# Two-layer block: gated linear recurrence, latent attention, and feed-forward layers

A Trainium2 kernel in raw Bass, and a series of changes to it. Each change is traced through the code, then its result is given.

The sync queue streams 360 weight chunks through the four slots of `raw`; ScalarE copies each chunk into `w_hi`, VectorE writes the remainder into `w_lo`, and TensorE multiplies from them. The counters `raw_in`, `w_hi_done`, `w_lo_done` and `chunk_used` order these four steps, chunk by chunk. Attention runs head pair by head pair as a software pipeline: a live call of `pair` projects one pair while earlier pairs go through transposes, scores, softmax and the value product. Scores sit in PSUM banks 4 and 5, probabilities in `probs` (a view of `utmp`), and row statistics in columns of `stats`. VectorE, ScalarE, GpSimd and TensorE hand these over through semaphores such as `s_mm`, `s_max`, `s_exp` and `p_done`, whose targets are functions of the pair index p.

## The inputs

The reference program's inputs, by name, type and shape:

~~~text
x: float32 [1, 256, 2048]
positions: int32 [1, 256]
norm_mix: float32 [2, 2048]
norm_ffn: float32 [2, 2048]
lru_w_in: float32 [1, 2048, 4096]
lru_b_in: float32 [1, 4096]
lru_conv_w: float32 [1, 4, 2048]
lru_conv_b: float32 [1, 2048]
lru_w_gate: float32 [1, 8, 256, 512]
lru_b_gate: float32 [1, 8, 512]
lru_lambda: float32 [1, 2048]
lru_w_out: float32 [1, 2048, 2048]
lru_b_out: float32 [1, 2048]
kv_norm_in: float32 [2048]
w_dkv: float32 [2048, 576]
kv_latent_norm: float32 [512]
w_ukv: float32 [512, 16, 256]
k_norm: float32 [192]
w_dq: float32 [1, 2048, 512]
q_latent_norm: float32 [1, 512]
w_uq: float32 [1, 512, 16, 192]
q_norm: float32 [1, 192]
w_o: float32 [1, 2048, 2048]
ffn_w_in: float32 [2, 2048, 11264]
ffn_w_out: float32 [2, 5632, 2048]
~~~

## The kernel

This version passes the check below. Parts that the changes do not touch are left out, as marked.

~~~python
from contextlib import ExitStack
import numpy as np
import concourse.bass as bass
from concourse import mybir
F32 = mybir.dt.float32
F32R = mybir.dt.float32r
I32 = mybir.dt.int32
ALU = mybir.AluOpType
ACT = mybir.ActivationFunctionType
AX = mybir.AxisListType
P = 128
SEQ = 256
NT = SEQ // P
D = 2048
KT = D // P
FF = 5632
W = 512
KC = 4
FB = FF // W
NB = D // W
HEADS, NOPE, ROPE, QK, VD = 16, 128, 64, 192, 128
PAIRS = HEADS // 2
KV_LORA = Q_LORA = 512
DKV = KV_LORA + ROPE
HALF = DKV // 2
LT = KV_LORA // P
EPS = 1e-6
SCALE = 1.0 / float(np.sqrt(QK))
NEG = -1e30
C_REC = 0
C_GATE = C_REC + 16
C_GEL = C_GATE + 4
C_LOUT = C_GEL + 16
C_UP0 = C_LOUT + 16
C_DOWN0 = C_UP0 + 8 * FB
C_DKV = C_DOWN0 + 4 * FB
C_DQ = C_DKV + 8
C_PAIR = C_DQ + 4
C_WO = C_PAIR + 2 * PAIRS
C_UP1 = C_WO + 16
C_DOWN1 = C_UP1 + 8 * FB
CHUNKS = C_DOWN1 + 4 * FB
DOWN_C = (C_LOUT, C_DOWN0, C_WO, C_DOWN1)
DOWN_G = (4, FB, 4, FB)
# ... lines 45 to 48 left out
ROWS_A = 90
B_IN, CONV_W, CONV_B = 0, 32, 96
ROWS_B = 112
B_GATE, LAM = 0, 32
ROWS_C = 48
def act_slot(g):
    return 4 * g if g < 2 else 8 + 4 * (g % 2)
TWO_PI = (6.28125, float(np.floor((2 * np.pi - 6.28125) * 2 ** 20) / 2 ** 20))
TWO_PI += (float(2 * np.pi - sum(TWO_PI)),)
PI_DOWN = 3.1415925
def build_program(nc, a, out):
    x, positions = a["x"], a["positions"]
    ctx = ExitStack()
    with ctx:
        def sb(name, shape, dt=F32, stack=ctx):
            return stack.enter_context(nc.sbuf_tensor(name, shape, dt))
        def sem(name):
            return ctx.enter_context(nc.semaphore(name))
# ... lines 67 to 82 left out
        with nc.sbuf_tensor("feat", [P, 4 * FB, SEQ], F32) as feat:
# ... lines 84 to 114 left out
        flat = feat[:, :, :].rearrange("p a b -> p (a b)")
        xn = flat[:, 0:NT * D].rearrange("p (t d) -> p t d", t=NT)
        ckr = flat[:, 0:NT * DKV].rearrange("p (t d) -> p t d", t=NT)
        cq = flat[:, 5 * SEQ:5 * SEQ + NT * Q_LORA].rearrange("p (t d) -> p t d", t=NT)
        gi = gtmp[:, :, :].rearrange("p t w -> p (t w)").rearrange("p (a b) -> p a b", a=4)
        probs = utmp[:, :, :].rearrange("p a b -> p (a b)")[:, 0:2 * 3 * P].rearrange("p (e k) -> p e k", e=2)
        sq = gtmp[:, :, :].rearrange("p t w -> p (t w)")[:, 0:NT * 2 * QK].rearrange("p (t e d) -> p t e d", t=NT, e=2)
        junk = utmp[:, :, :].rearrange("p a b -> p (a b)")[:, 0:2 * W].rearrange("p (t w) -> p t w", t=NT)
        ps = [ctx.enter_context(nc.psum_tensor(f"bank{i}", [P, W], F32)) for i in range(8)]
        SS_X, SS_D, SS_T, RS = 0, 2, 10, 12
        SS_C, RS_C, SS_Q, RS_Q, SS_KR = 20, 22, 24, 26, 28
        SS_K, RS_K, SS_QH, RS_QH = 30, 34, 38, 42
        NMX, PSUMS, RPS = 50, 54, 58
        SS_KR4, QK_EPS4, INV_QK4, WAIT_SLOT, POOL_SLOT = 64, 68, 72, 76, 77
        x_in = [sem(f"x_in{t}") for t in range(NT)]
        vec_in = sem("vec_in")
        vec_bc_in = sem("vec_bc_in")
        rope_in = sem("rope_in")
        bout_in = sem("bout_in")
        raw_in = [sem(f"raw_in{s}") for s in range(4)]
        w_hi_done = sem("w_hi_done")
        w_lo_done = sem("w_lo_done")
        chunk_used = sem("chunk_used")
        consts = sem("consts")
        cols_mm = sem("cols_mm")
# ... lines 140 to 239 left out
        def rope_loads():
            yield posi[:, :], positions[0].rearrange("(t p) -> p t", p=P)
            yield invf[:, :], a["inv_freq"][0:1, :].broadcast_to([P, 32])
            yield rope_g[:, 0, :], a["k_norm"][NOPE:QK].rearrange("(o d) -> o d", o=1).broadcast_to([P, ROPE])
            yield rope_g[:, 1, :], a["q_norm"][0:1, NOPE:QK].broadcast_to([P, ROPE])
        vec_loads, rope_in_loads = list(vector_loads()), list(rope_loads())
        VEC_A, VEC_ALL, ROPE_ALL = 16 * 9, 16 * len(vec_loads), 16 * len(rope_in_loads)
        @block.sync
        def _(sp_):
            for t in range(NT):
                sp_.dma_start(h[:, t, :], x[0, t * P:(t + 1) * P, :]).then_inc(x_in[t], 16)
            def load(m, s, src, dst=None):
                if not (isinstance(m, int) and m == 0):
                    sp_.wait_ge(w_lo_done, 4 * m + s - 3)
                sp_.dma_start(raw[:, s, :, :] if dst is None else dst, src).then_inc(raw_in[s], 16)
            def tile_rows(w, r, c, width=W):
                return w[r:r + KC * P, :].rearrange("(k p) n -> p k n", p=P)[:, :, bass.ds(c, width)]
            w_in = a["lru_w_in"][0]
            for s in range(4):
                load(0, s, tile_rows(w_in, s * KC * P, D))
            for dst, src in vec_loads[9:]:
                sp_.dma_start(dst, src, allow_slow_non_contiguous=True).then_inc(vec_bc_in, 16)
            with sp_.Fori(1, NB) as j:
                for s in range(4):
                    load(j + C_REC // 4, s, tile_rows(w_in, s * KC * P, j * W + D))
            gate_rows = a["lru_w_gate"][0].rearrange("n d e -> (n d) e")
            for s in range(4):
                load(C_GATE // 4, s, tile_rows(gate_rows, s * KC * P, 0))
            with sp_.Fori(0, NB) as j:
                for s in range(4):
                    load(j + C_GEL // 4, s, tile_rows(w_in, s * KC * P, j * W))
            def down(w, c0, groups):
                by_group = w.rearrange("(g k p) n -> p g k n", k=KC, p=P)
                with sp_.Fori(0, groups) as g:
                    for b in range(NB):
                        src = by_group[:, bass.ds(g, 1), :, b * W:(b + 1) * W]
                        load(g + c0 // 4, b, src.rearrange("p g k n -> p (g k) n"))
            def up(w, c0):
                with sp_.Fori(0, FB) as i:
                    for c in range(8):
                        col = i * W + (c // 4) * FF
                        load(2 * i + (c0 // 4 + c // 4), c % 4, tile_rows(w, (c % 4) * KC * P, col))
            down(a["lru_w_out"][0], C_LOUT, 4)
            up(a["ffn_w_in"][0], C_UP0)
            down(a["ffn_w_out"][0], C_DOWN0, FB)
            for j in range(8):
                src = a["w_dkv"][2 * j * P:(2 * j + 2) * P, :].rearrange("(k p) n -> p k n", p=P)
                dst = raw[:, j % 4, :, :].rearrange("p k n -> p (k n)")[:, 0:2 * DKV]
                load((C_DKV + j) // 4, j % 4, src, dst.rearrange("p (k n) -> p k n", k=2))
            for s in range(4):
                load(C_DQ // 4, s, tile_rows(a["w_dq"][0], s * KC * P, 0))
            w_ukv = a["w_ukv"].rearrange("c h d -> c (h d)")
            w_uq = a["w_uq"][0].rearrange("c h d -> c (h d)")
            with sp_.Fori(0, PAIRS // 2) as i:
                for u in range(2):
                    load(i + C_PAIR // 4, 2 * u, tile_rows(w_ukv, 0, i * (2 * W) + u * W))
                    dst = raw[:, 2 * u + 1, :, :].rearrange("p k n -> p (k n)")[:, 0:KC * 2 * QK]
                    load(i + C_PAIR // 4, 2 * u + 1, tile_rows(w_uq, 0, i * (4 * QK) + u * 2 * QK, 2 * QK),
                         dst.rearrange("p (k n) -> p k n", k=KC))
            down(a["w_o"][0], C_WO, 4)
            up(a["ffn_w_in"][1], C_UP1)
            down(a["ffn_w_out"][1], C_DOWN1, FB)
            out_v = out[0].rearrange("(t p) d -> p t d", p=P)
            for b in range(NB):
                sp_.wait_ge(h_done, 3 * NB + b + 1)
                sp_.dma_start(out_v[:, :, b * W:(b + 1) * W], h[:, :, b * W:(b + 1) * W]).then_inc(stored, 16)
            sp_.wait_ge(stored, 16 * NB)
        def col(row_tile, c):
            return cols[:, row_tile, c:c + 1]
        def stat(c, n=1):
            return stats[:, c:c + n]
        gain = {"x": G_MIX0, 0: G_FFN0, 1: G_KV, "mix": G_MIX1, 2: G_FFN1}
        def hT_psum(b, q):
            return ps[2 * b + q // 2][:, (q % 2) * SEQ:(q % 2 + 1) * SEQ]
        def xT_psum(b, q):
            return ps[4 + q][:, 0:SEQ]
        def lru_bank(idx, q):
            return ps[4 * (idx % 2) + q][:, 0:SEQ]
        def latent_psum(i, q):
            return ps[6 - 2 * i + q // 2][:, (q % 2) * SEQ:(q % 2 + 1) * SEQ]
        def kv_psum(t):
            return ps[t][:, :].rearrange("p (e d) -> p e d", e=2)
        def q_psum(t):
            return ps[2 + t][:, 0:2 * QK].rearrange("p (e d) -> p e d", e=2)
        def seen(t):
            return slice(0, P) if t == 0 else slice(P, 3 * P)
        def score_psum(e, t):
            return ps[4 + e][:, seen(t)]
        def prob(e, t):
            return probs[:, e, seen(t)]
        def mask_of(t):
            return mask[:, 0:P] if t == 0 else mask[:, P:3 * P]
        def gate_block_done(eng, n):
            if n % 2:
                eng.wait_ge(chunk_used, C_GATE + n // 2 + 1)
            else:
                eng.wait_ge(gate_half, n // 2 + 1)
        def source_ready(eng, d, g):
            if d == 0:
                eng.wait_ge(y_done, g + 1)
            elif d == 2:
                eng.wait_ge(o_done, 2 * g + 2)
            else:
                f0 = FB * (d // 2)
                eng.wait_ge(gT_act, g + (f0 + 1))
                eng.wait_ge(gT_dve, g + (f0 + 1))
        def chunk_size(n):
            if C_DKV <= n < C_DQ:
                return 2 * DKV
            return KC * 2 * QK if C_PAIR <= n < C_WO and n % 2 else KC * W
        def flat_chunk(buf, s, size):
            return buf[:, s, :, :].rearrange("p k n -> p (k n)")[:, 0:size]
        @block.scalar
        def _(act):
            A = nc.scalar
            def split(m, s, of_pair=False):
                if isinstance(m, int) and 4 * m + s >= CHUNKS:
                    return
                size = chunk_size(4 * m + s if isinstance(m, int) else s + (C_PAIR if of_pair else 0))
                act.wait_ge(raw_in[s], 16 * m + 16)
                if not (isinstance(m, int) and m == 0):
                    act.wait_ge(chunk_used, 4 * m + s - 3)
                A.activation(flat_chunk(w_hi, s, size), flat_chunk(raw, s, size), ACT.Copy).then_inc(w_hi_done, 1)
            def act_tiles(kind, b):
                if kind != "x":
                    act.wait_ge(hT_mm, kind * NB + b + 1)
                for q in range(4):
                    k = 4 * b + q
                    if kind == "x":
                        act.wait_ge(xT_mm, k + 1)
                    A.activation(act_hi[:, k, :], xT_psum(b, q) if kind == "x" else hT_psum(b, q), ACT.Copy,
                                 scale=col(0, gain[kind] + k)).then_inc(act_hi_done, 1)
                    if kind == 1 and q % 2:
                        A.activation(feat[:, k - 1:k + 1, :].rearrange("p a b -> p (a b)"), ps[2 * b + q // 2][:, :],
# ... lines 374 to 382 left out
            def stationary(d, g, slot):
                source_ready(act, d, g)
                if not isinstance(g, int) or g >= 4:
                    act.wait_ge(chunk_used, 4 * g + (DOWN_C[d] - 4))
                elif d == 2:
                    act.wait_ge(chunk_used, DOWN_C[d] - (g == 0))
                else:
                    act.wait_ge(chunk_used, DOWN_C[d] - 3 + g)
                A.activation(act_hi[:, slot:slot + 4, :], feat[:, bass.ds(4 * g, 4), :], ACT.Copy).then_inc(st_hi, 1)
            def gT_out(i, n):
                act.wait_ge(gT_mm, n)
                A.activation(feat[:, bass.ds(4 * i, 2), :], ps[4][:, :].rearrange("p (a b) -> p a b", a=2),
                             ACT.Copy).then_inc(gT_act, 1)
            def down(d):
                def group(g, slot_next, last=False):
                    for b in range(NB):
                        if b == 0 and isinstance(g, int) and g == 0 and d in (1, 3):
# ... lines 400 to 443 left out
            def first_split(kk):
                act.wait_ge(raw_in[0], 16)
                A.activation(w_hi[:, 0, kk, :], raw[:, 0, kk, :],
                             ACT.Copy).then_inc(w_hi_done if kk == KC - 1 else w0_hi, 1)
            def first_tile(k):
                act.wait_ge(xT_mm, k + 1)
                A.activation(act_hi[:, k, :], xT_psum(0, k), ACT.Copy,
                             scale=col(0, gain["x"] + k)).then_inc(act_hi_done, 1)
            first_split(0)
            first_split(1)
# ... lines 454 to 459 left out
            first_tile(3)
            A.activation(xn[:, 1, W:2 * W], h[:, 1, W:2 * W], ACT.Copy, scale=stat(RS + 1)).then_inc(xn_act, 1)
            for b in range(1, 4):
                split(0, b)
                if b == 1:
                    A.activation(xn[:, 1, 2 * W:D], h[:, 1, 2 * W:D], ACT.Copy, scale=stat(RS + 1)).then_inc(xn_act, 1)
                act_tiles("x", b)
            def rec_hi_block(n):
                act.wait_ge(conv_done, n // 2 + 1)
                if n == 0:
                    act.wait_ge(rope_done, 1)
                    act.wait_ge(decay_done, 1)
                if n >= 4:
                    gate_block_done(act, n - 4)
                A.activation(rec_split[:, n % 4, 0, :, :], feat[:, 2 * n:2 * n + 2, :], ACT.Copy).then_inc(rec_hi, 1)
            for n in range(C_REC, C_GATE):
                j = n // 4
                if n == 5:
                    act.wait_ge(lam_done, 1)
                    A.activation(sp[:, 1, :], sp[:, 0, :], ACT.Exp, scale=-1.0).then_inc(lam_exp, 1)
                if n == 5:
                    act.wait_ge(angles_done, 1)
                    A.activation(ang[:, 5, :, :], ang[:, 2, :, :], ACT.Sin)
                    A.activation(ang[:, 6, :, :], ang[:, 2, :, :], ACT.Sin, scale=-1.0)
                    A.activation(ang[:, 7, :, :], ang[:, 4, :, :], ACT.Sin).then_inc(sin_done, 1)
                if n % 4 == 3:
                    act.wait_ge(chunk_used, n + 1)
                    act.wait_ge(cols_done, 3)
                    if j:
                        act.wait_ge(conv_done, j)
                    for q in range(4):
                        A.activation(utmp[:, q, 3:3 + SEQ], lru_bank(j, q), ACT.Identity,
                                     bias=col(1, B_IN + KT + 4 * j + q)).then_inc(act_hi_done, 1)
                if n in (7, 11):
                    rec_hi_block(n // 4 * 2 - 2)
                    rec_hi_block(n // 4 * 2 - 1)
                split((n + 4) // 4, n % 4)
            for c in range(4):
                for n in (2 * c, 2 * c + 1):
# ... lines 499 to 501 left out
                    for q in range(4):
                        dst = feat[:, 16 + 2 * n + q, :] if q < 2 else gi[:, 2 * (n % 2) + q - 2, :]
                        A.activation(dst, lru_bank(4 + n, q), ACT.Sigmoid,
                                     bias=col(2, B_GATE + 4 * n + q)).then_inc(act_hi_done, 1)
                    if n + 4 < 8:
                        rec_hi_block(n + 4)
                split((C_GATE + c + 4) // 4, c)
            def decay_tiles(k0):
# ... lines 510 to 515 left out
                for k in range(k0, k0 + 4):
                    A.activation(feat[:, 32 + k % 8, :], feat[:, 16 + k, :], ACT.Exp,
                                 scale=decay[:, 0, k:k + 1]).then_inc(a_done, 1)
                act.wait_ge(a_done, k0 + 4)
                if k0:
                    act.wait_ge(z_done, k0 // 4)
                A.activation(feat[:, 40:44, :], feat[:, 32 + k0 % 8:36 + k0 % 8, :], ACT.Square)
                for k in range(k0, k0 + 4):
                    A.activation(feat[:, 16 + k, :], feat[:, 16 + k, :], ACT.Tanh,
                                 scale=decay[:, 1, k:k + 1]).then_inc(tanh_done, 1)
            def sqrt_batch(bt):
                act.wait_ge(z_done, 2 * (bt + 1))
                s8 = feat[:, 16 + 8 * bt:24 + 8 * bt, :]
                A.activation(s8, s8, ACT.Sqrt).then_inc(sqrt_done, 1)
            for s in range(16):
                n = C_GEL + s
                if s % 4 == 3:
# ... lines 533 to 538 left out
                    for q in range(4):
                        A.activation(gi[:, q, :], lru_bank(12 + j, q), ACT.Gelu_apprx_tanh,
                                     bias=col(1, B_IN + 4 * j + q)).then_inc(act_hi_done, 1)
                if s == 12:
                    stationary(0, 0, act_slot(0))
# ... lines 544 to 551 left out
            for j in range(8):
                if j == 0:
                    act_tiles(1, 3)
                    act.wait_ge(hT_copied, 8)
                    act.wait_ge(act_lo_done, LO0[1] + 16)
                act.wait_ge(chunk_used, C_DKV + j + 1)
                for k in (2 * j, 2 * j + 1):
                    A.activation(act_hi[:, k, :], feat[:, k, :], ACT.Copy,
                                 scale=col(0, G_MIX1 + k)).then_inc(act_hi_done, 1)
                if j == 7:
                    act.wait_ge(rstd_done, 2)
                    act.wait_ge(act_lo_done, LO0["mix"] + 16)
                    for t in range(NT):
                        for hf in range(2):
                            A.activation(ckr[:, t, hf * HALF:(hf + 1) * HALF], ps[2 * hf + t][:, 0:HALF], ACT.Copy,
                                         scale=stat(RS + 4 + t)).then_inc(ckr_done, 1)
                    act.wait_ge(ckr_done, 4)
                    act.wait_ge(h_sq, 2 * NB)
# ... lines 570 to 575 left out
            def latent_hi(i, g0):
                act.wait_ge(cT_mm, i + 1)
                for q in range(LT):
                    A.activation(act_hi[:, 4 * i + q, :], latent_psum(i, q), ACT.Copy,
                                 scale=col(0, g0 + q)).then_inc(c_hi, 1)
            for j in range(4):
                if j == 2:
                    latent_hi(0, G_CKV)
                if j == 3:
                    act.wait_ge(chunk_used, C_DQ + 4)
                    act.wait_ge(c_sq, 1)
                    for t in range(NT):
# ... lines 588 to 592 left out
            def pair(m, u, live=True, mid=True, old=True, first=False, last=False):
                p = 2 * m + u
                def values():
                    act.wait_ge(k_norm, p + 1)
                    for t in range(NT):
                        i = A.activation(v_sb[:, u, t, :, :], kv_psum(t)[:, :, NOPE:NOPE + VD], ACT.Copy)
                    i.then_inc(v_done, 1)
                if old:
                    for e in range(2):
                        act.wait_ge(s_max, 2 * p - 3 + e)
                        for t in range(NT):
                            sl = prob(e, t)
                            i = A.activation(sl, sl, ACT.Exp, bias=stat(NMX + 2 * e + t), scale=-1.0,
                                             accum_out=stat(PSUMS + 2 * e + t))
                    i.then_inc(s_exp, 1)
                if first:
                    latent_hi(1, G_CQ)
                if live:
                    act.wait_ge(chunk_used, 2 * p + (C_PAIR + 1))
                    if not first:
                        act.wait_ge(q_ss, p)
                    for t in range(NT):
                        i = A.activation(sq[:, t, :, 0:NOPE], kv_psum(t)[:, :, 0:NOPE], ACT.Square)
                    i.then_inc(k_sq, 1)
                if mid:
                    act.wait_ge(t_mm, p)
                    A.activation(knT[:, :, :].rearrange("p e s -> p (e s)"), ps[4][:, :], ACT.Copy, scale=col(0, G_KN))
                    A.activation(qnT[:, :, :].rearrange("p e s -> p (e s)"), ps[5][:, :], ACT.Copy,
                                 scale=col(0, G_QN)).then_inc(t_act, 1)
                if live:
                    split(m + (C_PAIR // 4 + 1), 2 * u)
                if old:
                    act.wait_ge(pt_mm, p - 1)
                    A.activation(pT[:, 0, :], ps[7][:, 0:3 * P], ACT.Copy).then_inc(pt_act, 1)
                if first:
                    values()
                if live:
                    act.wait_ge(chunk_used, 2 * p + (C_PAIR + 2))
                    act.wait_ge(k_ss, p + 1)
                    for t in range(NT):
                        i = A.activation(sq[:, t, :, :], q_psum(t), ACT.Square)
                    i.then_inc(q_sq, 1)
                if old:
                    act.wait_ge(o_mm, p - 1)
                    A.activation(feat[:, bass.ds(2 * p - 4, 2), :], ps[7][:, :].rearrange("p (e s) -> p e s", e=2),
                                 ACT.Copy).then_inc(o_done, 1)
                if live:
                    if not first:
                        values()
                    if last:
                        stationary(2, 0, act_slot(0))
                    split(m + (C_PAIR // 4 + 1), 2 * u + 1, True)
            pair(0, 0, mid=False, old=False, first=True)
            pair(0, 1, old=False)
            with act.Fori(1, PAIRS // 2 - 1) as m:
                pair(m, 0)
                pair(m, 1)
            pair(PAIRS // 2 - 1, 0)
            pair(PAIRS // 2 - 1, 1, last=True)
            pair(PAIRS // 2, 0, live=False)
            pair(PAIRS // 2, 1, live=False, mid=False)
            down(2)
            up(1, C_UP1, 2)
            down(3)
        @block.vector
        def _(dve):
            V = nc.vector
            def split(m, s, of_pair=False):
                if isinstance(m, int) and 4 * m + s >= CHUNKS:
                    return
                size = chunk_size(4 * m + s if isinstance(m, int) else s + (C_PAIR if of_pair else 0))
                dve.wait_ge(w_hi_done, 4 * m + s + 1)
                V.tensor_tensor(flat_chunk(w_lo, s, size), flat_chunk(raw, s, size),
                                flat_chunk(w_hi, s, size).bitcast(F32), ALU.subtract).then_inc(w_lo_done, 1)
            def lo_tile(k, src, g):
                return V.scalar_tensor_tensor(out=act_lo[:, k, :], in0=src, scalar=g,
                                              in1=act_hi[:, k, :].bitcast(F32), op0=ALU.mult, op1=ALU.subtract)
            def act_tiles(kind, b):
                for q in range(4):
                    k = 4 * b + q
                    if kind == "x":
                        dve.wait_ge(act_hi_done, k + 1)
                    elif q % 2 == 0:
# ... lines 676 to 688 left out
            def stationary(g, slot, n):
                dve.wait_ge(st_hi, n)
                V.tensor_tensor(act_lo[:, slot:slot + 4, :], feat[:, bass.ds(4 * g, 4), :],
                                act_hi[:, slot:slot + 4, :].bitcast(F32), ALU.subtract).then_inc(st_lo, 1)
            def gT_out(i, n):
                dve.wait_ge(gT_mm, n)
                V.tensor_copy(feat[:, bass.ds(4 * i + 2, 2), :],
                              ps[5][:, :].rearrange("p (a b) -> p a b", a=2)).then_inc(gT_dve, 1)
            def down(d):
                def group(g, slot_next, last=False):
                    for b in range(NB):
                        if b == 0 and isinstance(g, int) and g == 0 and d in (1, 3):
# ... lines 701 to 718 left out
                if d < 3:
# ... lines 720 to 722 left out
                    V.tensor_reduce(stat(SS_T, 2), stat(SS_D, NT * NB).rearrange("p (t b) -> p t b", t=NT),
                                    AX.X, ALU.add).then_inc(ms_done, 1)
            def up(f, c0, d):
                def body(i, first):
# ... lines 727 to 747 left out
            def step(ins):
                n_prep[0] += 1
                ins.then_inc(prep, 1)
                dve.wait_ge(prep, n_prep[0])
# ... lines 752 to 765 left out
            def columns(r, n_rows):
                dve.wait_ge(cols_mm, r + 1)
                V.tensor_copy(cols[:, r, 0:n_rows], ps[3 + r][:, 0:n_rows]).then_inc(cols_done, 1)
            dve.wait_ge(ident_done, 1)
            dve.wait_ge(x_rstd, 1)
            V.tensor_scalar(diag[:, 0, :], ident[:, :], stat(RS), None, ALU.mult).then_inc(x_diag, 1)
            columns(0, ROWS_A)
            V.tensor_scalar(xn[:, 0, W:D], h[:, 0, W:D], stat(RS), None, ALU.mult).then_inc(xn_dve, 1)
            dve.wait_ge(x_rstd, 2)
            V.tensor_scalar(diag[:, 1, :], ident[:, :], stat(RS + 1), None, ALU.mult).then_inc(x_diag, 1)
            def first_split(kk):
                if kk < KC - 1:
# ... lines 778 to 780 left out
                V.tensor_tensor(w_lo[:, 0, kk, :], raw[:, 0, kk, :], w_hi[:, 0, kk, :].bitcast(F32),
                                ALU.subtract).then_inc(w_lo_done if kk == KC - 1 else w0_lo, 1)
            def first_tile(k):
                dve.wait_ge(act_hi_done, k + 1)
                lo_tile(k, xT_psum(0, k), col(0, gain["x"] + k)).then_inc(act_lo_done, 1)
# ... lines 786 to 797 left out
            def rec_lo_block(n):
                dve.wait_ge(rec_hi, n + 1)
                V.tensor_tensor(rec_split[:, n % 4, 1, :, :], feat[:, 2 * n:2 * n + 2, :],
                                rec_split[:, n % 4, 0, :, :].bitcast(F32), ALU.subtract).then_inc(rec_lo, 1)
# ... lines 802 to 817 left out
            for n in range(C_REC, C_GATE):
# ... lines 819 to 821 left out
                if n == 4:
# ... lines 823 to 825 left out
                    V.tensor_scalar(sp[:, 2, :], cols[:, 2, LAM:LAM + KT], -1.0, 0.0, ALU.mult,
                                    ALU.max).then_inc(lam_done, 1)
                if n == 5:
                    dve.wait_ge(lam_exp, 1)
                    y, s1, s2, q1 = sp[:, 1, :], sp[:, 3, :], sp[:, 4, :], sp[:, 5, :]
                    step(V.tensor_scalar(s1, y, 2.0, None, ALU.add))
                    step(V.reciprocal(s1, s1))
                    step(V.tensor_tensor(s1, s1, y, ALU.mult))
                    step(V.tensor_tensor(s2, s1, s1, ALU.mult))
                    step(V.tensor_scalar(q1, s2, 1.0 / 15, None, ALU.mult))
                    for c in (13, 11, 9, 7, 5, 3):
                        step(V.scalar_tensor_tensor(out=q1, in0=q1, scalar=1.0 / c, in1=s2, op0=ALU.add, op1=ALU.mult))
                    step(V.scalar_tensor_tensor(out=q1, in0=q1, scalar=1.0, in1=s1, op0=ALU.add, op1=ALU.mult))
                    step(V.scalar_tensor_tensor(out=q1, in0=q1, scalar=2.0, in1=sp[:, 2, :], op0=ALU.mult, op1=ALU.add))
                    V.tensor_scalar(decay[:, 0, :], q1, -8.0, None, ALU.mult)
                    V.tensor_scalar(decay[:, 1, :], q1, 8.0, None, ALU.mult).then_inc(decay_done, 1)
                if n == 4:
                    dve.wait_ge(rope_in, ROPE_ALL)
                    step(V.tensor_copy(posf[:, :], posi[:, :]))
                    for t in range(NT):
                        step(V.tensor_scalar(ang[:, 0, t, :], invf[:, :], posf[:, t:t + 1], None, ALU.mult))
                    reduce_angle(2, 1, 0.0, 0.0)
                    reduce_angle(4, 3, 0.25, float(np.pi / 2))
                    V.tensor_copy(posf[:, :], posi[:, :]).then_inc(angles_done, 1)
                if n % 4 == 3:
                    convolve(n // 4)
                if n in (7, 11):
                    rec_lo_block(n // 4 * 2 - 2)
                    rec_lo_block(n // 4 * 2 - 1)
# ... lines 855 to 860 left out
            def gain_of_input(hb):
# ... lines 862 to 865 left out
                dve.wait_ge(z_step, hb + 1)
                V.tensor_scalar(t4, t4, 1e-34, None, ALU.max).then_inc(z_done, 1)
            def scans(bt):
                dve.wait_ge(sqrt_done, bt + 1)
# ... lines 870 to 873 left out
                for k in range(8 * bt, 8 * bt + 8):
                    V.tensor_tensor_scan(feat[:, k, :], feat[:, 32 + k % 8, :], feat[:, 16 + k, :], 0.0,
                                         ALU.mult, ALU.add).then_inc(scan_done, 1)
            for s in range(16):
                n = C_GEL + s
# ... lines 879 to 906 left out
            V.tensor_tensor(rot_k[:, :, 32:64], kraw[:, :, 0:32], rope_s[:, 0, :, 32:64], ALU.mult)
            V.tensor_tensor(kr_all[:, :, :], kraw, rope_c[:, 0, :, :], ALU.mult).then_inc(kr_step, 1)
            dve.wait_ge(kr_step, 1)
            V.tensor_tensor(kr_all[:, :, :], kr_all[:, :, :], rot_k[:, :, :], ALU.add).then_inc(kr_step, 1)
            dve.wait_ge(kr_step, 2)
            def latent_norm(i, buf, rs):
                dve.wait_ge(c_rstd, i + 1)
                for t in range(NT):
                    k = V.tensor_scalar(buf[:, t, 0:KV_LORA], buf[:, t, 0:KV_LORA], stat(rs + t), None, ALU.mult)
                k.then_inc(c_norm, 1)
# ... lines 917 to 923 left out
            for j in range(4):
                if j == 2:
                    latent_lo(0, G_CKV)
                if j == 3:
                    dve.wait_ge(chunk_used, C_DQ + 4)
                    for t in (1, 0):
                        if t == 0:
                            dve.wait_ge(cq_sq, 1)
                        V.tensor_scalar(cq[:, t, :], ps[4 + t][:, :], stat(RS + 4 + t), None,
                                        ALU.mult).then_inc(cq_done, 1)
                    dve.wait_ge(cq_done, 2)
                    latent_norm(1, cq, RS_Q)
                split((C_DQ + j + 4) // 4, j)
            def pair(m, u, live=True, mid=True, old=True, last=False):
                p = 2 * m + u
                def least():
                    dve.wait_ge(s_mm, p)
                    V.memset(stat(WAIT_SLOT), 0.0)
                    for e in range(2):
                        for t in range(NT):
                            i = V.tensor_tensor_reduce(prob(e, t), score_psum(e, t), mask_of(t), -SCALE, 3e38,
                                                       ALU.add, ALU.min, stat(NMX + 2 * e + t))
                        i.then_inc(s_max, 1)
                if old:
                    dve.wait_ge(s_exp, p - 1)
                    V.reciprocal(stat(RPS, 4), stat(PSUMS, 4)).then_inc(s_step, 1)
                    dve.wait_ge(s_step, p - 1)
                    for e in range(2):
                        for t in range(NT):
                            i = V.tensor_scalar(prob(e, t), prob(e, t), stat(RPS + 2 * e + t), None, ALU.mult)
                    i.then_inc(p_done, 1)
                if mid:
                    dve.wait_ge(t_mm, p)
                    V.tensor_copy(krT[:, :], ps[6][:, 0:SEQ])
                    for e in range(2):
                        rows_e = slice(e * ROPE, (e + 1) * ROPE)
                        i = V.tensor_copy(qrT[rows_e, e, :], ps[6][rows_e, SEQ:2 * SEQ])
                    i.then_inc(t_dve, 1)
                if live and not mid:
                    latent_lo(1, G_CQ)
                if live:
                    dve.wait_ge(k_sq, p + 1)
                    V.tensor_reduce(stat(SS_K, 4), sq[:, :, :, 0:NOPE], AX.X, ALU.add).then_inc(k_ss, 1)
                if old:
                    dve.wait_ge(pt_mm, p - 1)
                    V.tensor_copy(pT[:, 1, :], ps[6][:, 0:3 * P]).then_inc(pt_dve, 1)
                if isinstance(m, int) and p == PAIRS:
                    split(C_WO // 4, 2)
                if mid:
                    split(m + (C_PAIR // 4 + (u + 1) // 2), (2 * u + 3) % 4, True)
                if live:
                    dve.wait_ge(k_rs, p + 1)
                    for t in range(NT):
                        rs = stat(RS_K + 2 * t, 2)[:, :, None]
                        V.tensor_tensor(kn[:, t, :, :], kv_psum(t)[:, :, 0:NOPE], rs.broadcast_to([P, 2, NOPE]),
                                        ALU.mult)
                        i = V.tensor_tensor(kr[:, t, :, :], kr_all[:, t, None, :].broadcast_to([P, 2, ROPE]),
                                            rs.broadcast_to([P, 2, ROPE]), ALU.mult)
                    i.then_inc(k_norm, 1)
                if live:
                    dve.wait_ge(q_sq, p + 1)
                    V.tensor_reduce(stat(SS_QH, 4), sq[:, :, :, :], AX.X, ALU.add).then_inc(q_ss, 1)
                    if last:
                        stationary(0, act_slot(0), DOWN_G0[2] + 1)
                    else:
                        split(m + (C_PAIR // 4 + 1), 2 * u)
                if mid:
                    least()
                if live:
                    dve.wait_ge(q_rs, p + 1)
                    for t in range(NT):
                        rs = stat(RS_QH + 2 * t, 2)[:, :, None]
                        i = V.tensor_tensor(qn[:, t, :, :], q_psum(t), rs.broadcast_to([P, 2, QK]), ALU.mult)
                    i.then_inc(q_step, 1)
                    dve.wait_ge(q_step, 2 * p + 1)
                    sn = rope_s[:, 1, :, None, :].broadcast_to([P, NT, 2, ROPE])
                    cs = rope_c[:, 1, :, None, :].broadcast_to([P, NT, 2, ROPE])
                    V.tensor_tensor(rot[:, :, :, 0:32], qn[:, :, :, NOPE + 32:QK], sn[:, :, :, 0:32], ALU.mult)
                    V.tensor_tensor(rot[:, :, :, 32:64], qn[:, :, :, NOPE:NOPE + 32], sn[:, :, :, 32:64], ALU.mult)
                    V.tensor_tensor(qr[:, :, :, :], qn[:, :, :, NOPE:QK], cs, ALU.mult).then_inc(q_step, 1)
                    dve.wait_ge(q_step, 2 * p + 2)
                    V.tensor_tensor(qr[:, :, :, :].rearrange("p t e d -> p (t e d)"),
                                    qr[:, :, :, :].rearrange("p t e d -> p (t e d)"),
                                    rot[:, :, :, :].rearrange("p t e d -> p (t e d)"), ALU.add).then_inc(q_norm, 1)
            pair(0, 0, mid=False, old=False)
            pair(0, 1, old=False)
            with dve.Fori(1, PAIRS // 2 - 1) as m:
                pair(m, 0)
                pair(m, 1)
            pair(PAIRS // 2 - 1, 0)
            pair(PAIRS // 2 - 1, 1, last=True)
            pair(PAIRS // 2, 0, live=False)
# ... lines 1016 to 1020 left out
        def _(pool):
            G = nc.gpsimd
            n_pool = [0]
            def step(ins):
                n_pool[0] += 1
                ins.then_inc(pool_step, 1)
                pool.wait_ge(pool_step, n_pool[0])
# ... lines 1028 to 1040 left out
            def rstd(ss, rs, n, width, signal):
                step(G.tensor_scalar(stat(rs, n), stat(ss, n), 1.0 / width, EPS, ALU.mult, ALU.add))
                G.tensor_tensor(stat(rs, n), stat(rs, n), minus_half[:, 0:n], ALU.pow).then_inc(signal, 1)
# ... lines 1044 to 1063 left out
            pool.wait_ge(y_done, 4)
            pool.dma_start(bout[:, :], a["lru_b_out"][0:1, :].broadcast_to([P, D])).then_inc(bout_in, 16)
            pool.wait_ge(bout_in, 16)
            for t in range(NT):
# ... lines 1068 to 1084 left out
            with pool.Fori(0, PAIRS) as p:
                for n, (ss_ready, ss, more, rs, signal) in enumerate((
                        (k_ss, SS_K, SS_KR4, RS_K, k_rs), (q_ss, SS_QH, QK_EPS4, RS_QH, q_rs))):
                    pool.wait_ge(ss_ready, p + 1)
                    G.tensor_tensor(stat(rs, 4), stat(ss, 4), stat(more, 4), ALU.add).then_inc(pair_step, 1)
                    pool.wait_ge(pair_step, 4 * p + (2 * n + 1))
                    G.tensor_tensor(stat(rs, 4), stat(rs, 4), stat(INV_QK4, 4), ALU.mult).then_inc(pair_step, 1)
# ... lines 1092 to 1096 left out
        def _(pe):
            T = nc.tensor
# ... lines 1099 to 1106 left out
            def chunk_rows(buf, s, kk):
                return buf[:, s, kk, :]
            def chunk(m, s, outs, k0, first, last, width=W, rows_of=chunk_rows, between=None, at=2):
                pe.wait_ge(w_lo_done, 4 * m + s + 1)
                for kk in range(KC):
# ... lines 1112 to 1115 left out
            def transpose_h(d, b):
# ... lines 1117 to 1121 left out
                i.then_inc(hT_mm, 1)
            def down_block(d, g, slot, b, first=False, last=False, between=None):
                if b == 0:
                    pe.wait_ge(st_lo, g + (DOWN_G0[d] + 1))
                if first:
# ... lines 1127 to 1139 left out
                    elif d == 2 and b == 2:
                        pe.wait_ge(s_max, 2 * PAIRS)
                    elif d == 2 and b == 3:
                        pe.wait_ge(o_done, PAIRS)
# ... lines 1144 to 1149 left out
            def down(d):
                def group(g, slot, first=False, last=False):
                    for b in range(NB):
                        down_block(d, g, slot, b, first, last)
# ... lines 1154 to 1190 left out
            def columns(r, n_rows):
                T.transpose(ps[3 + r][:, 0:n_rows], rows[0:n_rows, r, :],
                            ident[0:n_rows, 0:n_rows]).then_inc(cols_mm, 1)
# ... lines 1194 to 1222 left out
            def in_tiles(idx, s, kks):
                return lru_tiles(idx, s, kks, lambda kk: (act_hi[:, 4 * s + kk, :], act_lo[:, 4 * s + kk, :]),
                                 s == 0 and kks[0] == 0, s == 3 and kks[-1] == 3)
            def in_block(idx, m):
                for s in range(4):
                    pe.wait_ge(w_lo_done, 4 * m + s + 1)
                    in_tiles(idx, s, range(4)).then_inc(chunk_used, 1)
# ... lines 1230 to 1274 left out
            for j in range(8):
                pe.wait_ge(act_lo_done, LO0[1] + max(8, 4 * (j // 2 + 1)))
                pe.wait_ge(w_lo_done, C_DKV + j + 1)
                for kk in range(2):
                    for hf in range(2):
                        def dkv_rows(buf, s, r):
                            return flat_chunk(buf, s, 2 * DKV)[:, r * DKV:(r + 1) * DKV]
# ... lines 1282 to 1298 left out
            def q_rows(buf, s, kk):
                return flat_chunk(buf, s, KC * 2 * QK)[:, kk * 2 * QK:(kk + 1) * 2 * QK]
            def transpose_heads(p, old):
                pe.wait_ge(q_norm, p)
                if old:
                    pe.wait_ge(s_max, 2 * p - 2)
                for e in range(2):
                    for t in range(NT):
# ... lines 1307 to 1314 left out
                i.then_inc(t_mm, 1)
            def transpose_probs(p, mid=True):
                pe.wait_ge(p_done, p - 1)
                if mid:
# ... lines 1319 to 1343 left out
            def pair(m, u, mid=True, old=True):
                p = 2 * m + u
                if mid:
                    pe.wait_ge(v_done, p)
                    pe.wait_ge(k_norm, p)
                else:
                    pe.wait_ge(ckr_done, 4)
                    pe.wait_ge(c_lo, LT)
                chunk(m + C_PAIR // 4, 2 * u, (ps[0][:, :], ps[1][:, :]), 0, True, True,
                      between=None if mid else lambda: transpose_latent(1, cq), at=3)
                if mid:
                    transpose_heads(p, old)
                else:
                    pe.wait_ge(c_lo, 2 * LT)
                chunk(m + C_PAIR // 4, 2 * u + 1, (ps[2][:, 0:2 * QK], ps[3][:, 0:2 * QK]), LT, True, True,
                      2 * QK, q_rows, between=(lambda: transpose_probs(p)) if old else None)
                if old:
                    attend(p, u)
                if mid:
                    scores(p)
# ... lines 1364 to 1380 left out
NAMES = ["x", "positions", "norm_mix", "norm_ffn", "lru_w_in", "lru_b_in", "lru_conv_w", "lru_conv_b", "lru_w_gate",
         "lru_b_gate", "lru_lambda", "lru_w_out", "lru_b_out", "kv_norm_in", "w_dkv", "kv_latent_norm", "w_ukv",
         "k_norm", "w_dq", "q_latent_norm", "w_uq", "q_norm", "w_o", "ffn_w_in", "ffn_w_out"]
def kernel(**inputs):
# ... lines 1385 to 1390 left out
    for name, arr in arrays.items():
        aps[name] = nc.dram_tensor(f"in_{name}", arr.shape, mybir.dt.from_np(arr.dtype), kind="ExternalInput").ap()
        feeds[f"in_{name}"] = arr
    out = nc.dram_tensor("out", (1, SEQ, D), F32, kind="ExternalOutput").ap()
# ... lines 1395 to 1398 left out
~~~

## The check

Each version is built for the chip and then run in the instruction-level simulator with its race detector on. The run must end, and the outputs must be finite and agree with the reference within bounds. A version can fail by a data race (a PSUM bank conflict among them), a semaphore race, a deadlock, NaN or inf, wrong values, a read of memory that it has not written, or a refusal by the build. The simulator fills memory that was never written with NaN and refuses most reads of bytes that still belong to an earlier tile.

## Change 1, to the kernel above

This one passes the check and is taken as given; a later change starts from it.

~~~diff
--- before.py
+++ after.py
@@ -477,7 +477,7 @@
                 if n == 5:
                     act.wait_ge(lam_done, 1)
                     A.activation(sp[:, 1, :], sp[:, 0, :], ACT.Exp, scale=-1.0).then_inc(lam_exp, 1)
-                if n == 5:
+                if n == 4:
                     act.wait_ge(angles_done, 1)
                     A.activation(ang[:, 5, :, :], ang[:, 2, :, :], ACT.Sin)
                     A.activation(ang[:, 6, :, :], ang[:, 2, :, :], ACT.Sin, scale=-1.0)
~~~

## Change 2, on top of change 1

~~~diff
--- before.py
+++ after.py
@@ -124,7 +124,7 @@
         SS_X, SS_D, SS_T, RS = 0, 2, 10, 12
         SS_C, RS_C, SS_Q, RS_Q, SS_KR = 20, 22, 24, 26, 28
         SS_K, RS_K, SS_QH, RS_QH = 30, 34, 38, 42
-        NMX, PSUMS, RPS = 50, 54, 58
+        MX, NMX, PSUMS, RPS = 46, 50, 54, 58
         SS_KR4, QK_EPS4, INV_QK4, WAIT_SLOT, POOL_SLOT = 64, 68, 72, 76, 77
         x_in = [sem(f"x_in{t}") for t in range(NT)]
         vec_in = sem("vec_in")
@@ -602,7 +602,7 @@
                         act.wait_ge(s_max, 2 * p - 3 + e)
                         for t in range(NT):
                             sl = prob(e, t)
-                            i = A.activation(sl, sl, ACT.Exp, bias=stat(NMX + 2 * e + t), scale=-1.0,
+                            i = A.activation(sl, sl, ACT.Exp, bias=stat(NMX + 2 * e + t),
                                              accum_out=stat(PSUMS + 2 * e + t))
                     i.then_inc(s_exp, 1)
                 if first:
@@ -641,7 +641,7 @@
                         values()
                     if last:
                         stationary(2, 0, act_slot(0))
-                    split(m + (C_PAIR // 4 + 1), 2 * u + 1, True)
+                    split(m + (C_PAIR // 4 + 1), 2 * u + 1)
             pair(0, 0, mid=False, old=False, first=True)
             pair(0, 1, old=False)
             with act.Fori(1, PAIRS // 2 - 1) as m:
@@ -657,10 +657,10 @@
         @block.vector
         def _(dve):
             V = nc.vector
-            def split(m, s, of_pair=False):
+            def split(m, s):
                 if isinstance(m, int) and 4 * m + s >= CHUNKS:
                     return
-                size = chunk_size(4 * m + s if isinstance(m, int) else s + (C_PAIR if of_pair else 0))
+                size = chunk_size(4 * m + s) if isinstance(m, int) else KC * W
                 dve.wait_ge(w_hi_done, 4 * m + s + 1)
                 V.tensor_tensor(flat_chunk(w_lo, s, size), flat_chunk(raw, s, size),
                                 flat_chunk(w_hi, s, size).bitcast(F32), ALU.subtract).then_inc(w_lo_done, 1)
@@ -839,7 +839,7 @@
                     step(V.scalar_tensor_tensor(out=q1, in0=q1, scalar=2.0, in1=sp[:, 2, :], op0=ALU.mult, op1=ALU.add))
                     V.tensor_scalar(decay[:, 0, :], q1, -8.0, None, ALU.mult)
                     V.tensor_scalar(decay[:, 1, :], q1, 8.0, None, ALU.mult).then_inc(decay_done, 1)
-                if n == 4:
+                if n == 2:
                     dve.wait_ge(rope_in, ROPE_ALL)
                     step(V.tensor_copy(posf[:, :], posi[:, :]))
                     for t in range(NT):
@@ -936,18 +936,21 @@
                 split((C_DQ + j + 4) // 4, j)
             def pair(m, u, live=True, mid=True, old=True, last=False):
                 p = 2 * m + u
-                def least():
-                    dve.wait_ge(s_mm, p)
+                if old:
+                    dve.wait_ge(s_mm, p - 1)
                     V.memset(stat(WAIT_SLOT), 0.0)
                     for e in range(2):
                         for t in range(NT):
-                            i = V.tensor_tensor_reduce(prob(e, t), score_psum(e, t), mask_of(t), -SCALE, 3e38,
-                                                       ALU.add, ALU.min, stat(NMX + 2 * e + t))
-                        i.then_inc(s_max, 1)
+                            i = V.tensor_tensor_reduce(prob(e, t), score_psum(e, t), mask_of(t), SCALE, -3e38,
+                                                       ALU.add, ALU.max, stat(MX + 2 * e + t))
+                        i.then_inc(s_step, 1)
+                        dve.wait_ge(s_step, 3 * p - 5 + e)
+                        V.tensor_scalar(stat(NMX + 2 * e, 2), stat(MX + 2 * e, 2), -1.0, None,
+                                        ALU.mult).then_inc(s_max, 1)
                 if old:
                     dve.wait_ge(s_exp, p - 1)
                     V.reciprocal(stat(RPS, 4), stat(PSUMS, 4)).then_inc(s_step, 1)
-                    dve.wait_ge(s_step, p - 1)
+                    dve.wait_ge(s_step, 3 * p - 3)
                     for e in range(2):
                         for t in range(NT):
                             i = V.tensor_scalar(prob(e, t), prob(e, t), stat(RPS + 2 * e + t), None, ALU.mult)
@@ -970,7 +973,7 @@
                 if isinstance(m, int) and p == PAIRS:
                     split(C_WO // 4, 2)
                 if mid:
-                    split(m + (C_PAIR // 4 + (u + 1) // 2), (2 * u + 3) % 4, True)
+                    split(m + (C_PAIR // 4 + (u + 1) // 2), (2 * u + 3) % 4)
                 if live:
                     dve.wait_ge(k_rs, p + 1)
                     for t in range(NT):
@@ -987,20 +990,19 @@
                         stationary(0, act_slot(0), DOWN_G0[2] + 1)
                     else:
                         split(m + (C_PAIR // 4 + 1), 2 * u)
-                if mid:
-                    least()
-                if live:
                     dve.wait_ge(q_rs, p + 1)
                     for t in range(NT):
                         rs = stat(RS_QH + 2 * t, 2)[:, :, None]
                         i = V.tensor_tensor(qn[:, t, :, :], q_psum(t), rs.broadcast_to([P, 2, QK]), ALU.mult)
                     i.then_inc(q_step, 1)
                     dve.wait_ge(q_step, 2 * p + 1)
-                    sn = rope_s[:, 1, :, None, :].broadcast_to([P, NT, 2, ROPE])
-                    cs = rope_c[:, 1, :, None, :].broadcast_to([P, NT, 2, ROPE])
-                    V.tensor_tensor(rot[:, :, :, 0:32], qn[:, :, :, NOPE + 32:QK], sn[:, :, :, 0:32], ALU.mult)
-                    V.tensor_tensor(rot[:, :, :, 32:64], qn[:, :, :, NOPE:NOPE + 32], sn[:, :, :, 32:64], ALU.mult)
-                    V.tensor_tensor(qr[:, :, :, :], qn[:, :, :, NOPE:QK], cs, ALU.mult).then_inc(q_step, 1)
+                    for t in range(NT):
+                        sn = rope_s[:, 1, t, None, :].broadcast_to([P, 2, ROPE])
+                        cs = rope_c[:, 1, t, None, :].broadcast_to([P, 2, ROPE])
+                        V.tensor_tensor(rot[:, t, :, 0:32], qn[:, t, :, NOPE + 32:QK], sn[:, :, 0:32], ALU.mult)
+                        V.tensor_tensor(rot[:, t, :, 32:64], qn[:, t, :, NOPE:NOPE + 32], sn[:, :, 32:64], ALU.mult)
+                        i = V.tensor_tensor(qr[:, t, :, :], qn[:, t, :, NOPE:QK], cs, ALU.mult)
+                    i.then_inc(q_step, 1)
                     dve.wait_ge(q_step, 2 * p + 2)
                     V.tensor_tensor(qr[:, :, :, :].rearrange("p t e d -> p (t e d)"),
                                     qr[:, :, :, :].rearrange("p t e d -> p (t e d)"),
~~~

The change moves softmax's reduction into the next `pair` as a negated maximum, splits full-width pair chunks inside loops, computes angles earlier and rotates queries per tile. Two things are to be checked: whether the `s_mm`, `s_step` and `s_max` counts match the scores each wait needs, and whether the mask, `SCALE` and `NMX` signs give `Exp` the score minus its row maximum.

TensorE issues `scores(p)` in pair p, and the removed `least` of pair p waited for `s_mm` p. The reduction now opens the next old pair under `dve.wait_ge(s_mm, p - 1)`, so it reads those same scores. From p = 2 each old pair adds three to `s_step`, reaching 3p-5, 3p-4 and, after `reciprocal`, 3p-3: exactly the three waits. `s_max` reaches 2p-3 and 2p-2, which are ScalarE's `2 * p - 3 + e` and the 2p-2 of `transpose_heads`. VectorE arrives there needing nothing of TensorE past its pair p-1, so no circle closes.

The kernel hid masked keys with `NEG` = -1e30, `-SCALE` and `ALU.min`, so the scale multiplies score plus mask. With `SCALE` and `ALU.max`, masked keys lie near -7.2e28, `MX` (free columns 46 to 49) is the row maximum, and `NMX` its negation. `Exp` without `scale=-1.0` therefore receives score minus maximum.

Loop splits now take 2048 columns on both engines, holding loaded `w_dq` leftovers past 1536 that `q_rows` never reads; the per-tile rotation forms the same products, and the angle code still waits for `rope_in` first.

Verdict: it passes the check.

Result: the version passed the check.

## Change 3, on top of change 2

~~~diff
--- before.py
+++ after.py
@@ -344,18 +344,16 @@
                 eng.wait_ge(gT_act, g + (f0 + 1))
                 eng.wait_ge(gT_dve, g + (f0 + 1))
         def chunk_size(n):
-            if C_DKV <= n < C_DQ:
-                return 2 * DKV
-            return KC * 2 * QK if C_PAIR <= n < C_WO and n % 2 else KC * W
+            return 2 * DKV if C_DKV <= n < C_DQ else KC * W
         def flat_chunk(buf, s, size):
             return buf[:, s, :, :].rearrange("p k n -> p (k n)")[:, 0:size]
         @block.scalar
         def _(act):
             A = nc.scalar
-            def split(m, s, of_pair=False):
+            def split(m, s):
                 if isinstance(m, int) and 4 * m + s >= CHUNKS:
                     return
-                size = chunk_size(4 * m + s if isinstance(m, int) else s + (C_PAIR if of_pair else 0))
+                size = chunk_size(4 * m + s) if isinstance(m, int) else KC * W
                 act.wait_ge(raw_in[s], 16 * m + 16)
                 if not (isinstance(m, int) and m == 0):
                     act.wait_ge(chunk_used, 4 * m + s - 3)
~~~

The change drops the narrower size for odd pair chunks from `chunk_size` and the `of_pair` argument from ScalarE's `split`. Two things are to be checked: whether every column of `raw` that the wider `split` reads was written and is not being overwritten, and whether `w_hi` and `w_lo` keep the row layout that `q_rows` reads within their first `KC * 2 * QK` columns.

Loop iterations already use 2048 columns, so the diff widens the odd pair chunks with an integer `m`, such as VectorE's 197 and 199 before the pairs, 201 in `pair(0, 1)` and 211 in `pair(PAIRS // 2 - 1, 0)`. Their loads fill columns 0 to 1535 of slots 1 and 3. The rest holds `w_dq` chunks 193 and 195, loaded at full width and confirmed by `raw_in[s]`. Those columns are next written by `w_o` chunks 213 and 215, whose `load` waits for `w_lo_done` 210 and 212, after chunks 209 and 211 are split. Every column read is written and still.

Each load places row kk at flat columns 384·kk onward, and `split` works column by column on the same flat view. Widening leaves columns 0 to 1535 in place and only adds 512 more; `q_rows` slices within `KC * 2 * QK` = 1536. Overwriting the wide part of `w_hi` is ordered too: chunk 197 waits for `chunk_used` 194, so chunk 193 is consumed, and VectorE starts on `w_lo` only after `w_hi_done` 198. The operands of TensorE are unchanged.

Verdict: it passes the check.

Result: the version passed the check.

## Change 4, to the kernel above

~~~diff
--- before.py
+++ after.py
@@ -602,7 +602,7 @@
                         act.wait_ge(s_max, 2 * p - 3 + e)
                         for t in range(NT):
                             sl = prob(e, t)
-                            i = A.activation(sl, sl, ACT.Exp, bias=stat(NMX + 2 * e + t), scale=-1.0,
+                            i = A.activation(sl, sl, ACT.Exp, bias=stat(NMX + 2 * e + t),
                                              accum_out=stat(PSUMS + 2 * e + t))
                     i.then_inc(s_exp, 1)
                 if first:
@@ -641,7 +641,7 @@
                         values()
                     if last:
                         stationary(2, 0, act_slot(0))
-                    split(m + (C_PAIR // 4 + 1), 2 * u + 1, True)
+                    split(m + (C_PAIR // 4 + 1), 2 * u + 1)
             pair(0, 0, mid=False, old=False, first=True)
             pair(0, 1, old=False)
             with act.Fori(1, PAIRS // 2 - 1) as m:
~~~

The change removes `scale=-1.0` from the softmax `Exp` activation and the `True` argument from ScalarE's second `split` call in `pair`. Two things are to be checked: whether the signs that `least` gives `prob` and `NMX` make the `Exp` argument the score minus its row maximum, and whether ScalarE's extent of `raw` and `w_hi` covers what VectorE's `split` and `q_rows` read.

`least` writes `prob` as `-SCALE` times score plus mask and takes the row minimum into `NMX`, so `prob` is the negated scaled score and `NMX` the negated row maximum. The Trainium skill's page "ScalarE: Activation LUTs" gives an activation as func(scale · in + bias). With `scale=-1.0` a masked key, where `NEG` = -1e30 makes `prob` about +7.2e28, yields exp of -7.2e28, which is zero. Without it the argument is `prob` plus `NMX`, still about +7.2e28, and fp32 exp overflows above about 88.

In the loop ScalarE's `split` gets size `chunk_size(1)` or `chunk_size(3)`, 2048 columns, while VectorE and `q_rows` use 1536. The extra columns of `raw` hold loaded `w_dq` data, so this extent covers its readers and is harmless.

VectorE's `pair(0, 1)` runs the first `least` and brings `s_max` to 2. ScalarE's first old pair, m = 1 and u = 0, then applies `Exp` in place to `prob(0, 0)`, 128 columns of `probs` in `utmp`. Every masked key there becomes infinity, and `accum_out` carries it into `PSUMS`.

Verdict: it produces NaN or inf.

Result: the version produced NaN or inf.

~~~text
NonfiniteError: dt.float32@utmp_set:[[1040, 128], [1, 128]]_acted has 8142 nonfinite elements, 49.69482421875%
~~~
